# A change to a kernel

A Trainium2 kernel in Tile for eight cores. Each change is traced through the code before it is run; then its result is given, and at the end why.

## The inputs

From the reference program:

~~~python
D_MODEL = 1024
BATCH = 1
SEQ = 512
DEPTH = 2
CTX_LEN = 256
GRID_W = 64
N_MIXERS = 3
E_BRANCH = 2 * D_MODEL
MLA_HEADS = D_MODEL // 64
MLA_NOPE = 128
MLA_ROPE = 64
MLA_V = 128
MLA_WIDTH = MLA_HEADS * MLA_V
MLA_Q_RANK = D_MODEL // 4
MLA_KV_RANK = D_MODEL // 8
MLA_SPLITS = (MLA_Q_RANK, MLA_Q_RANK + MLA_KV_RANK, MLA_Q_RANK + MLA_KV_RANK + MLA_ROPE)
MLA_IN = MLA_Q_RANK + MLA_KV_RANK + MLA_ROPE + MLA_WIDTH
ROPE_BASE = 10000.0
Q_BLOCK = 128
S5_GROUP = 16
S5_GROUPS = E_BRANCH // S5_GROUP
S5_STATE = 64
S5_CHUNK = 128
DT_MIN = 0.001
DT_MAX = 0.1
CONV_WIDTH = 31
CONV_PAD = CONV_WIDTH // 2
DEEPNORM_ALPHA = (2.0 * DEPTH) ** 0.25
DEEPNORM_BETA = (8.0 * DEPTH) ** -0.25
NORM_EPS = 1e-6
kernel_name = "hybrid_mla_s5_conformer_dit_block"
~~~

## The kernel

This version passes the check below. Parts that the changes do not touch are left out, as marked.

~~~python
import math
import numpy as np
import concourse.bass as bass
from concourse import mybir
from concourse.masks import make_identity
BF = mybir.dt.bfloat16
F32 = mybir.dt.float32
ALU = mybir.AluOpType
AF = mybir.ActivationFunctionType
AX = mybir.AxisListType
ALL8 = ("core_a", "core_b", "hbm")
RG = [list(range(8))]
SCALE = 192.0 ** -0.5
ALPHA = 4.0 ** 0.25
# ... lines 15 to 22 stand in the diff
        "ctx": (None, ALL8, None),
        "w_mod": (None, None, ALL8),
        "b_mod": (None, ALL8),
        "mla_w_uq": (None, None, ALL8),
        "mla_w_uk": (None, None, ALL8, None),
# ... lines 28 to 67 left out
LIFE = dict(
    crow=0, bmrow=0, gnb=0, krtab=0, wdn=0, wm0=0, csil=0, crem=0, mmine0=0, xT=0, hf32=0, hh=0, hl=0, ssq=0, sqj=0, rst=0, qk=0,
    rt=0, snd=0, ctab=1, wrot=2, wrope=2, wuq=1, wuk=1, wT=1, wabs=2, qtab=2, wga=1, HA=1, qa=3, qf=3, qp=3, r1=2, r2=2, G=3, ckn=3, oT=3, vT=4, wuv=3,
    pe=3, pt=3, nm=3, sm=3, rs=3, gT=3, VG=4, wm1=3, cs=3, mmine1=3, wout0=4, xp=8, gtb0=4, gr0=4, sel=5, st=4, mv=4, rs0=4, h2s=5,
    lngb=5, gr1=7, us=6, U=7, Vb=6, W=6, Z=6, rta=6, rtb=6, xa0=6, xa1=6, xa2=6, xa3=6,
    X=7, Win=6, CA=7, Tt=7, Ct=6, St=6, dec=6, yg=7, ysn=8, YG=8, wu=6, wg=8, wgl=8, H2=8, xrow=0, bgrow=8,
    lamr=0, ldt=0, LT=3, y17=3, f17=3, t17=3, m17=3, yk=3, tk=3, s17=3, c17=3, brawr=5, brawi=5, crwr=5, crwi=5, bt=5, drow=5,
# ... lines 75 to 80 stand in the diff
    return LIFE.get(name, 3 if name.startswith("p_") else 5 if name.startswith("px") else 99)
def _top(name):
    return _life(name) >= 4 and name not in ("wout0", "wout1", "wgl", "H2", "YG", "OG") or name.startswith("p_")
class Arena:
    def __init__(self, pool, size):
        self.pool, self.size, self.placed, self.stage, self.rings = pool, size, [], 0, {}
    def sb(self, shape, dt, name, life=None, top=None):
        if life is None:
            life = _life(name)
        n = 1
        for d in shape[1:]:
            n *= d
        n = -(-n * (4 if dt == F32 else 2) // 32) * 32
        busy = [(o, m) for o, m, b in sorted(self.placed) if b >= self.stage]
        if _top(name) if top is None else top:
            off = self.size - n
            for o, m in sorted(busy, key=lambda e: -(e[0] + e[1])):
                if off < o + m and off + n > o:
                    off = o - n
        else:
            off = 0
            for o, m in busy:
                if off + n > o and off < o + m:
                    off = o + m
        assert 0 <= off and off + n <= self.size, (name, off, n, self.stage)
        self.placed.append((off, n, life))
        return self.pool.tile(shape, dt, name=name, offset=off)
    def tile(self, shape, dt, name, tag=None, bufs=2):
        tag = tag or name
        r = self.rings.setdefault(tag, [0, []])
        if len(r[1]) < bufs:
            r[1].append(self.sb(shape, dt, name=tag if bufs == 1 else f"{tag}{len(r[1])}", life=_life(tag), top=_top(tag)))
        t = r[1][r[0] % bufs]
        r[0] += 1
        return t
def kernel(tc, ins, outs):
    E = mybir.EngineType
    with tc.sbuf_pool(name="const", bufs=1) as cp, tc.psum_pool(name="ps", bufs=2) as ps, \
            tc.tile_pool(name="dram", bufs=1, space=bass.MemoryType.DRAM) as dr, \
            tc.manual_schedule(engines={E.PE, E.DVE, E.Activation, E.Pool, E.SP}):
        _body(tc, ins, outs, cp, ps, dr)
def _body(tc, ins, outs, cp, ps, dr):
    nc = tc.nc
    out = outs[0]
    V, S, P, T = nc.vector, nc.scalar, nc.gpsimd, nc.tensor
# ... lines 126 to 130 left out
    wk = Arena(cp, 206 * 1024)
    sb = wk.sb
    def psS():
        return ps.tile([128, 1024], F32, name="psS", tag="S", bufs=3)
    def psM(dt=F32):
        return ps.tile([128, 512 if dt == F32 else 1024], dt, name="psM" + ("f" if dt == F32 else "b"), tag="M")
# ... lines 137 to 139 left out
    def exchange(*pieces, stream=None):
        dsts = [b[0] for p in pieces for b in p]
        with tc.collective(replica_groups=RG, shared_outs=dsts, sems=len(pieces), stream=stream) as cc:
            incs = []
            for sem, piece in zip(cc.sems, pieces):
                inc = 0
                for dst, src, pat, kind in piece:
                    inc += cc.remote_dma_broadcast_einops(dst, src, remote_sem=sem, **{kind: pat})
# ... lines 148 to 150 left out
    LD = nc.sync.dma_start
# ... lines 152 to 161 left out
    cst = sb([128, 417], F32, "cst")
# ... lines 163 to 174 left out
    idb = sb([128, 128], BF, "idb")
# ... lines 176 to 181 left out
    V.tensor_copy(out=idf[:], in_=idb[:])
# ... lines 183 to 185 left out
    def warm(n, ring=None):
        w = (ring or psM)()
        for _ in range(n):
            T.matmul(w[:, 0:512], zero[:, 0:128], zero[:], start=True, stop=True)
    def rsqrt_eps(o, i, p):
        P.tensor_scalar(out=o, in0=i, scalar1=EPS, scalar2=None, op0=ALU.add)
        P.tensor_tensor(out=o, in0=o, in1=nhalf[0:p, :].to_broadcast([p, o.shape[1]]), op=ALU.pow)
# ... lines 193 to 199 left out
    V.tensor_copy(out=cs[:, 0, :], in_=pm[:, 0:16])
    V.tensor_tensor(out=crem[:, 0, :], in0=pm[:, 0:16], in1=cs[:, 0, :], op=ALU.subtract)
    V.tensor_copy(out=cs[:, 1, :], in_=crem[:, 0, :])
    V.tensor_tensor(out=cs[:, 2, :], in0=crem[:, 0, :], in1=cs[:, 1, :], op=ALU.subtract)
# ... lines 204 to 206 left out
    V.tensor_copy(out=bmT[:], in_=pmb[:, 0:6])
    box = {}
    prep = s5_prep(nc, tc, locals())
    def run(units, n=1000):
        for _ in range(min(n, len(units))):
            units.pop(0)()
# ... lines 213 to 221 left out
        V.tensor_reduce(out=mine[:], in_=pm[:, 0:18].rearrange("p (t s c) -> p t c s", t=3, s=3), axis=AX.X, op=ALU.add)
# ... lines 223 to 229 left out
        V.tensor_scalar(out=sc1[:], in0=mods[l][:, 8:16, :], scalar1=1.0, scalar2=None, op0=ALU.add)
        mgs[l] = sb([128, 8, 2], BF, f"mg{l}")
        P.tensor_copy(out=mgs[l][:], in_=mods[l][:, 16:24, :])
        return mods[l], sc1
    sent = mod_send(0)
    after(LD(out=wdn[:, 4:8], in_=kpn(ins["mla_w_in"][0, 512:1024, 0:448])), box.get("gate", sent))
# ... lines 236 to 253 left out
    V.tensor_copy(out=xT[:].rearrange("p k t -> p (k t)"), in_=pxb[:, 0:768])
# ... lines 255 to 269 left out
        V.tensor_tensor(out=hl[:, sl, :], in0=hf32[:, sl, :], in1=hh[:, sl, :], op=ALU.subtract)
# ... lines 271 to 284 left out
    V.tensor_copy(out=wrope[:].rearrange("p k (h n) -> p k h n", h=2), in_=wuq[:].rearrange("p k (h n) -> p k h n", h=2)[:, :, :, 128:192])
# ... lines 286 to 288 left out
    for h in range(2):
        pb = psM(BF)
        T.transpose(pb[:, 0:128], wuk[:, h, :], idb[:])
        for kt in range(2):
            T.transpose(pb[:, 128 + 128 * kt:256 + 128 * kt], wuq[:, kt, 192 * h:192 * h + 128], idb[:])
        wtp.append(pb)
# ... lines 295 to 300 left out
        V.tensor_copy(out=wT[:, h].rearrange("p a c -> p (a c)"), in_=wtp[h][:, 0:384])
        if h == 0:
            rsqrt_eps(rst[:], ssq[:], 96)
    warm(WARMC, psS)
    pws = []
    pws_ = psS()
    for h in range(2):
        pw = pws_[:, 512 * h:512 * h + 512]
        for kt in range(2):
            T.matmul(pw[:, 128 * kt:128 * kt + 128], wT[:, h, 1 + kt, :], wT[:, h, 0, :], start=True, stop=True)
        pwv = pw[:, 0:256].rearrange("p (k c) -> p k c", k=2)
        pws.append(pwv)
    def gate_rows(l):
        mg = mgs[l]
        pg = psM(BF)
        for k in range(8):
            T.transpose(pg[0:2, 128 * k:128 * k + 128], mg[:, k, :], idb[:])
# ... lines 318 to 321 left out
    P.tensor_copy(out=sel[:, 0:64], in_=idb[0:2, 0:1].to_broadcast([2, 64]))
    P.tensor_copy(out=sel[:, 64:96], in_=idb[0:2, 1:2].to_broadcast([2, 32]))
    warm(WARMB)
# ... lines 325 to 329 left out
    V.tensor_tensor(out=rt[:, 0, :], in0=pD[0:96, 384:448], in1=krtab[:, 0:64], op=ALU.mult)
    V.tensor_tensor(out=rt1[:, :, 0, :], in0=krp[:, :, 1, :], in1=ksn[:, :, 0, :], op=ALU.mult)
    V.tensor_tensor(out=rt1[:, :, 1, :], in0=krp[:, :, 0, :], in1=ksn[:, :, 1, :], op=ALU.mult)
    V.scalar_tensor_tensor(out=qk[:, 0:256], in0=pD[0:96, 0:256], scalar=rst[:, 0:1], in1=gnb[:, 0:256], op0=ALU.mult, op1=ALU.mult)
    V.tensor_tensor(out=qk[:, 384:512].rearrange("p (a b) -> p a b", a=2),
                    in0=rt[:, 0:1, :].to_broadcast([96, 2, 64]), in1=rt[:, 1:2, :].to_broadcast([96, 2, 64]), op=ALU.add)
    V.scalar_tensor_tensor(out=qk[:, 256:384], in0=pD[0:96, 256:384], scalar=rst[:, 1:2], in1=gnb[:, 256:384], op0=ALU.mult, op1=ALU.mult)
    pT = psM()
# ... lines 338 to 340 left out
    for b0 in (0, 2):
# ... lines 342 to 346 left out
        ss = snd[:, b0:b0 + 2].rearrange("p b h t -> p (b h) t")
        gg = G[:, b0:b0 + 2].rearrange("p b h t -> p (b h) t")
        gpieces.append([
            (gg[:, :, 0:512].rearrange("p k (r t) -> p k r t", r=8), ss[:, :, 0:64], "R p k t -> S p k R t", "repeat"),
# ... lines 351 to 356 stand in the diff
    Crow = {ri: sb([128, 4, 64], BF, "crw" + ri) for ri in "ri"}
    first = True
    for ri, nm in (("r", "re"), ("i", "im")):
        bv = Braw[ri][:].rearrange("p (e j) i -> p e j i", j=2)
        src = ins["s5_b_" + nm][0].rearrange("d (q r j) p i -> r j p (d q) i", r=2, j=2)
# ... lines 362 to 367 left out
        LD(out=Crow[ri][:], in_=ins["s5_c_" + nm][0].rearrange("d (h g) o p -> (g o) (d h) p", h=2))
    drow = sb([2, 128], BF, "drow")
    LD(out=drow[:].rearrange("j (q i) -> j q i", i=16), in_=ins["s5_d"][0, :].rearrange("(q j i) -> j q i", j=2, i=16))
    box.update(Braw=Braw, Crow=Crow, drow=drow)
    xlat = sb([128, 512], BF, "xlat")
    xctx = sb([128, 256], BF, "xctx")
    for hf in range(2):
        LD(out=xlat[64 * hf:64 * hf + 64, :], in_=ins["x"][0][:, 512 * hf:512 * hf + 512])
    for q in range(4):
        LD(out=xctx[32 * q:32 * q + 32, :], in_=ins["ctx"][0][:, 256 * q:256 * q + 256])
    wuv = sb([128, 2, 128], BF, "wuv")
    LD(out=wuv[:], in_=ins["mla_w_uv"][0])
    LD(out=wm[1][:], in_=kpn(ins["w_mod"][1]))
    wout0 = sb([128, 16, 1024], BF, "wout0")
    for hf in range(8):
        LD(out=wout0[:, 2 * hf:2 * hf + 2, :], in_=kpn(ins["mla_w_out"][0, 256 * hf:256 * hf + 256, :]))
# ... lines 384 to 386 left out
        V.scalar_tensor_tensor(out=wabs[:, h, :, 1, :], in0=pwv, scalar=SCALE, in1=wabs[:, h, :, 0, :], op0=ALU.mult, op1=ALU.subtract)
    qtab = sb([128, 2, 8, 64], F32, "qtab")
    def qtab_fill():
        for g in range(4):
# ... lines 391 to 396 stand in the diff
            gtb0 = sb([128, 768], BF, "gtb0")
            pg = psS()
            for hf in range(2):
                T.matmul(pg[64 * hf:64 * hf + 64, 0:512], sel[:, 0:64], gr0[:, 512 * hf:512 * hf + 512], start=True, stop=True)
            for q in range(4):
                T.matmul(pg[32 * q:32 * q + 32, 512:768], sel[:, 64:96], gr0[:, 256 * q:256 * q + 256], start=True, stop=True, tile_position=(0, 32 * q))
            S.activation(out=gtb0[:], in_=pg[:, 0:768], func=AF.Copy)
        pg = psS()
        for lo, hi in ((0, 512), (512, 768)):
# ... lines 406 to 413 stand in the diff
    T.transpose(pb[:, 0:16], lnrow[:], idb[0:16, 0:16])
    lnT = sb([128, 16], F32, "lnT")
    V.tensor_copy(out=lnT[:], in_=pb[:, 0:16])
    wk.stage = 2
# ... lines 418 to 421 left out
    def qproj(h):
        pq.append(psS())
        for i, (wh, gh) in enumerate([(0, 0), (0, 1), (1, 0)]):
            for kt in range(2):
                for lo, hi in ((0, 512), (512, 768)):
                    T.matmul(pq[h][:, lo:hi], wabs[:, h, kt, wh, :], G[:, kt, gh, lo:hi], start=(i == 0 and kt == 0), stop=(i == 2 and kt == 1))
# ... lines 428 to 437 stand in the diff
        for kt in range(2):
            T.matmul(pr2[:], wrot[:, 2 * kt:2 * kt + 2].rearrange("p h a b i -> p (h a b i)"), G[:, kt, hl_, 0:512],
                     start=(hl_ == 0 and kt == 0), stop=(hl_ == 1 and kt == 1))
    for hl_ in range(2):
# ... lines 442 to 445 left out
    ckn = sb([128, 6, 128], BF, "ckn")
    pb = psM(BF)
    for kt in range(6):
        T.transpose(pb[:, 128 * kt:128 * kt + 128], G[:, 2, 0, 128 * kt:128 * kt + 128], idb[:])
    r1 = sb([128, 512], F32, "r1")
    r2 = sb([128, 512], F32, "r2")
    V.tensor_tensor(out=r2[:], in0=pr2[:], in1=qtab[:, 1].rearrange("p a b -> p (a b)"), op=ALU.mult)
    V.tensor_tensor(out=r1[:], in0=pr[:, 0:512], in1=qtab[:, 0].rearrange("p a b -> p (a b)"), op=ALU.mult)
    V.tensor_tensor(out=r1[:], in0=r1[:], in1=r2[:], op=ALU.add)
    S.activation(out=qf[:, 0, :], in_=pr[:, 0:768], func=AF.Copy, scale=SCALE)
    S.activation(out=qp[:, 0, :], in_=r1[:], func=AF.Copy)
    V.scalar_tensor_tensor(out=qf[:, 1, :], in0=pr[:, 0:768], scalar=SCALE, in1=qf[:, 0, :], op0=ALU.mult, op1=ALU.subtract)
# ... lines 458 to 465 stand in the diff
    VG = sb([128, 2, 8, 96], BF, "VG")
    pvs = {}
    def vproj(sl, w):
        pvs[w] = pv = psS()
        for h in range(2):
            T.matmul(pv[:, 512 * h:512 * h + w], wuv[:, h, :], oT[:, h, sl], start=True, stop=True)
    def vgate(sl, w, hs):
        V.tensor_tensor(out=vT[:, hs, sl], in0=pvs[w][:].rearrange("p (h t) -> p h t", h=2)[:, hs, 0:w], in1=gT[:, hs, sl], op=ALU.mult)
# ... lines 474 to 479 stand in the diff
            if lo < lo0:
                continue
            po = t["S"][h][:, lo:hi]
            T.matmul(po, qa[:, h, 0, qs], G[:, 2, 0, lo:hi], start=True, stop=False)
            T.matmul(po, qa[:, h, 0, qs], G[:, 2, 1, lo:hi], start=False, stop=False)
            T.matmul(po, qa[:, h, 1, qs], G[:, 2, 0, lo:hi], start=False, stop=False)
    def qk_rope(t):
        qs, lo0 = t["qs"], t["lo"]
        for lo, hi, qr in ((0, 512, qp), (512, 768, qf)):
            if lo < lo0:
                continue
            for i, (a, b) in enumerate(((0, 0), (0, 1), (1, 0))):
                for h in range(2):
                    hp = slice(64 * h, 64 * h + 64)
                    T.matmul(t["S"][h][:, lo:hi], qr[hp, a, qs], G[hp, 3, b, lo:hi], start=False, stop=(i == 2))
    def tmax(t):
        t["pe"] = wk.tile([128, 2, 768], BF, name="pe", tag="pe", bufs=3)
        t["nm"] = wk.tile([128, 2], F32, name="nm", tag="nm", bufs=3)
        t["sm"] = wk.tile([128, 2], F32, name="sm", tag="sm", bufs=3)
        t["rs"] = wk.tile([128, 2], F32, name="rs", tag="rs", bufs=3)
        for h in range(2):
            V.tensor_reduce(out=t["nm"][:, h:h + 1], in_=t["S"][h][:, t["lo"]:768], axis=AX.X, op=ALU.max, negate=True)
    def texp(t, h):
        S.activation(out=t["pe"][:, h, t["lo"]:768], in_=t["S"][h][:, t["lo"]:768], func=AF.Exp, bias=t["nm"][:, h:h + 1], scale=1.0,
                     accum_out=t["sm"][:, h:h + 1])
    def tnorm(t, h):
        p = t["pe"][:, h, t["lo"]:768]
        V.reciprocal(out=t["rs"][:, h:h + 1], in_=t["sm"][:, h:h + 1])
        V.tensor_scalar(out=p, in0=p, scalar1=t["rs"][:, h:h + 1], scalar2=None, op0=ALU.mult)
    def trans(t):
        lo = t["lo"]
        t["pt"] = pt = wk.tile([128, 2, 768], BF, name="pt", tag="pt", bufs=2)
        for h in range(2):
            pb = psM(BF)
            for kt in range(lo // 128, 6):
                T.transpose(pb[:, 128 * kt:128 * kt + 128], t["pe"][:, h, 128 * kt:128 * kt + 128], idb[:])
            if h == 0 and t is not tiles[5]:
                V.tensor_copy(out=pt[:, h, lo:768], in_=pb[:, lo:768])
            else:
                S.activation(out=pt[:, h, lo:768], in_=pb[:, lo:768], func=AF.Copy)
    def pv_(t):
        po = psM()
        k0 = t["lo"] // 128
        for kt in range(k0, 6):
            T.matmul(po[:, 0:256], ckn[:, kt, :], t["pt"][:, :, 128 * kt:128 * kt + 128], start=(kt == k0), stop=(kt == 5))
        S.activation(out=oT[:, :, t["qs"]], in_=po[:, 0:256].rearrange("p (h q) -> p h q", h=2), func=AF.Copy)
    tiles = [dict(qs=slice(128 * qi, 128 * qi + 128), lo=(0 if qi < 4 else 512)) for qi in range(6)]
    for i in range(7):
        cur = tiles[i] if i < 6 else None
        prv = tiles[i - 1] if 1 <= i < 7 else None
# ... lines 530 to 565 stand in the diff
                vgate(LAT, 512, slice(h, h + 1))
            vsend(LAT, slice(0, 64))
# ... lines 568 to 603 stand in the diff
    def moments(q):
# ... lines 605 to 613 stand in the diff
        T.matmul(q["pst"][:, 0:2], q["pair"], q["mv"][:], start=True, stop=True)
    def rstd(q):
        q["ms"] = ms = sb([128, 4], F32, "ms" + q["nm"])
        V.tensor_copy(out=ms[:, 0:2], in_=q["pst"][:, 0:2])
        V.scalar_tensor_tensor(out=ms[:, 2:3], in0=ms[:, 0:1], scalar=ms[:, 0:1], in1=ms[:, 1:2], op0=ALU.mult, op1=ALU.subtract)
        V.tensor_scalar(out=ms[:, 2:3], in0=ms[:, 2:3], scalar1=-1.0, scalar2=EPS, op0=ALU.mult, op1=ALU.add)
        P.tensor_tensor(out=ms[:, 3:4], in0=ms[:, 2:3], in1=nhalf[:], op=ALU.pow)
    def normed(q):
        q["xn"] = sb([128, q["n"]], BF, "xn" + q["nm"])
        V.tensor_scalar(out=q["xn"][:], in0=q["xp"][:], scalar1=q["ms"][:, 0:1], scalar2=q["ms"][:, 3:4], op0=ALU.subtract, op1=ALU.mult)
        q["h2"] = sb([128, q["J"], q["m"], q["w"]], BF, "h2" + q["nm"])
    hpieces = []
    def modulate(q, j0):
        n, w, J, m, c = q["n"], q["w"], q["J"], q["m"], q["c"]
        kv = lambda t: t[:].rearrange("p (i j) c -> p j i c", i=m)[:, j0:j0 + 2, :, c:c + 1].to_broadcast([128, 2, m, w])
        ph = psM(BF)
        for j in range(2):
            T.transpose(ph[:, 128 * j:128 * j + 128], q["xn"][:, 128 * (j0 + j):128 * (j0 + j) + 128], idb[:])
        phv = ph[:, 0:256].rearrange("p (j i t) -> p j i t", j=2, i=m)
        if j0 == 0:
            hm = sb([128, 2, m, w], F32, "hm" + q["nm"])
            V.tensor_tensor(out=hm[:], in0=phv, in1=kv(Am), op=ALU.mult)
            V.tensor_tensor(out=q["h2"][:, 0:2], in0=hm[:], in1=kv(Bm), op=ALU.add)
        else:
            for j in range(2):
                for i in range(m):
                    k = J * i + j0 + j
# ... lines 641 to 659 stand in the diff
    normed(con)
# ... lines 661 to 670 stand in the diff
    bgrow = sb([4, 128], BF, "bgrow")
    lnh = sb([128, 4, 512], BF, "lnh")
    for l in range(2):
        for i, nm in enumerate(("ln_g", "ln_b")):
            for h in range(2):
                LD(out=lnh[64 * h:64 * h + 64, 2 * l + i, :], in_=ins[nm][l:l + 1, 512 * h:512 * h + 512].to_broadcast([64, 512]))
# ... lines 677 to 679 left out
    for q in range(4):
        rows = slice(512 * q, 512 * q + 512)
        LD(out=wgl[:, 4 * q:4 * q + 4, 0:256], in_=kpn(ins["s5_w_glu"][0, rows, bass.ds(pid * 256, 256)]))
        LD(out=wgl[:, 4 * q:4 * q + 4, 256:512], in_=kpn(ins["s5_w_glu"][0, rows, bass.ds(pid * 256 + 2048, 256)]))
    wk.stage = 5
    usel = sb([128, 2, 1152], BF, "usel")
    P.memset(usel[:], 0.0)
    for w in range(2):
        P.tensor_copy(out=usel[:, w, :].rearrange("p (s x) -> p s x", x=144)[:, :, 0:16], in_=cst[:, 257 + 16 * w:273 + 16 * w].unsqueeze(1).to_broadcast([128, 8, 16]))
    sel1 = sb([2, 128], BF, "sel1")
    P.tensor_copy(out=sel1[:], in_=idb[0:2, 0:1].to_broadcast([2, 128]))
    wk.stage = 6
    s5_main(nc, tc, locals(), box)
def s5_prep(nc, tc, L):
    V, S, P, T = nc.vector, nc.scalar, nc.gpsimd, nc.tensor
    sb, wk, psM, psS = L["sb"], L["wk"], L["psM"], L["psS"]
    idb, cst, lamr, ldt, box = (L[k] for k in ("idb", "cst", "lamr", "ldt", "box"))
    LD, dr = L["LD"], L["dr"]
    act_table = L["act_table"]
    g = {}
    def w1(shape, dt, name):
        return wk.tile(shape, dt, name=name, tag=name, bufs=1)
    def n16(nm):
# ... lines 703 to 708 stand in the diff
    def raw():
        P.tensor_copy(out=lamr[64:96, :], in_=ldt[64:96, :].to_broadcast([32, 64]))
        act_table(AF.Exp)
        pb = psM(BF)
        for h in range(2):
            T.transpose(pb[64 * h:64 * h + 64, 0:96], lamr[:], idb[0:96, 0:96])
        g["LT"] = LT = w1([128, 3, 16], F32, "LT")
        for h in range(2):
            src = pb[64 * h:64 * h + 64, 0:96].rearrange("p (a q r j) -> p a q r j", q=4, r=2, j=2)[:, :, :, h, :]
            V.tensor_copy(out=LT[64 * h:64 * h + 64].rearrange("p c (d q j) -> p (c d) q j", d=2, q=4), in_=src)
        lr, dt, da, tt, f, tmp = (n16(s) for s in ("lr", "dt", "da", "tt", "f", "t1"))
        V.tensor_scalar(out=lr[:], in0=LT[:, 0, :], scalar1=-1e-4, scalar2=None, op0=ALU.min)
        S.activation(out=dt[:], in_=LT[:, 2, :], func=AF.Exp)
    def scan_angles():
        LT, lr, dt, da, tt, f, tmp = (g[k] for k in ("LT", "lr", "dt", "da", "tt", "f", "t1"))
        tt_(da[:], lr[:], dt[:], ALU.mult)
        V.scalar_tensor_tensor(out=tt[:], in0=LT[:, 1, :], scalar=1.0 / (2.0 * math.pi), in1=dt[:], op0=ALU.mult, op1=ALU.mult)
        reduce_turns(f[:], tt[:], tmp[:])
        ea, th, sn, sh2, cs = (n16(s) for s in ("ea", "th", "sn", "sh2", "cs"))
        y17, f17, t17, m17, s17, c17 = (w1([128, 16, 17], F32, s) for s in ("y17", "f17", "t17", "m17", "s17", "c17"))
        g.update(y17=y17, f17=f17, t17=t17, m17=m17, s17=s17, c17=c17)
        j17 = cst[:, 96:113].unsqueeze(1).to_broadcast([128, 16, 17])
        S.activation(out=th[:], in_=da[:], func=AF.Tanh, scale=0.5)
        S.activation(out=ea[:], in_=da[:], func=AF.Exp)
        P.tensor_tensor(out=m17[:], in0=da[:].unsqueeze(2).to_broadcast([128, 16, 17]), in1=j17, op=ALU.mult)
        P.tensor_tensor(out=y17[:], in0=f[:].unsqueeze(2).to_broadcast([128, 16, 17]), in1=j17, op=ALU.mult)
        S.activation(out=m17[:], in_=m17[:], func=AF.Exp)
# ... lines 736 to 738 left out
    def chunk_angles():
        y17, f17, t17, m17, s17, c17 = (g[k] for k in ("y17", "f17", "t17", "m17", "s17", "c17"))
        reduce_turns(f17[:], y17[:], t17[:])
        g["yk"] = yk = w1([128, 16, 48], F32, "yk")
        g["tk"] = w1([128, 16, 48], F32, "tk")
        for d in range(2):
            P.tensor_tensor(out=yk[:, 8 * d:8 * d + 8, :], in0=f17[:, 8 * d:8 * d + 8, 16:17].to_broadcast([128, 8, 48]),
                            in1=cst[:, 48 * d:48 * d + 48].unsqueeze(1).to_broadcast([128, 8, 48]), op=ALU.mult)
        S.activation(out=s17[:], in_=f17[:], func=AF.Sin, scale=TWO_PI)
        S.activation(out=c17[:], in_=f17[:], func=AF.Sin, scale=TWO_PI / 2)
        box["dec"] = dec = sb([128, 2, 2, 2, 192], F32, "dec")
        for h in range(2):
            for ri in range(2):
                V.tensor_copy(out=dec[:, :, h, ri].rearrange("p d (g k) -> p d g k", k=48),
                              in_=m17[:].rearrange("p (d g) j -> p d g j", d=2)[:, :, 4 * h:4 * h + 4, 16:17].to_broadcast([128, 2, 4, 48]))
        V.memset(dec[:, 0].rearrange("p h r (g k) -> p (h r g) k", k=48)[:, :, 0:1], 0.0)
        V.memset(dec[:, 1].rearrange("p h r (g k) -> p (h r g) k", k=48)[:, :, 47:48], 0.0)
    def powers():
        yk, tk, m17, s17, c17, sh2, cs, ea, th, sn, lr, LT, tmp = (g[k] for k in ("yk", "tk", "m17", "s17", "c17", "sh2", "cs", "ea", "th", "sn", "lr", "LT", "t1"))
        reduce_turns(yk[:], yk[:], tk[:])
        box["Ct"] = sb([128, 2, 384], BF, "Ct")
        box["St"] = St = sb([128, 2, 2, 384], BF, "St")
        S.activation(out=St[:, :, 0].rearrange("p d (g k) -> p d g k", k=48), in_=yk[:].rearrange("p (d g) k -> p d g k", d=2), func=AF.Sin, scale=TWO_PI)
        S.activation(out=St[:, :, 1].rearrange("p d (g k) -> p d g k", k=48), in_=yk[:].rearrange("p (d g) k -> p d g k", d=2), func=AF.Sin, scale=-TWO_PI)
        S.activation(out=tk[:], in_=yk[:], func=AF.Sin, scale=TWO_PI / 2)
        V.tensor_tensor(out=c17[:], in0=c17[:], in1=c17[:], op=ALU.mult)
        V.tensor_scalar(out=c17[:], in0=c17[:], scalar1=-2.0, scalar2=1.0, op0=ALU.mult, op1=ALU.add)
        g["Pp"] = Pp = w1([128, 2, 16, 17], BF, "Pp")
        V.tensor_tensor(out=Pp[:, 0], in0=m17[:], in1=c17[:], op=ALU.mult)
        V.tensor_tensor(out=Pp[:, 1], in0=m17[:], in1=s17[:], op=ALU.mult)
        em1, nre, nim, den, fre, fim = (n16(s) for s in ("em1", "nre", "nim", "den", "fre", "fim"))
        tt_(sh2[:], sh2[:], sh2[:], ALU.mult)
        tt_(nim[:], ea[:], sn[:], ALU.mult)
        tt_(den[:], lr[:], lr[:], ALU.mult)
        tt_(tmp[:], LT[:, 1, :], LT[:, 1, :], ALU.mult)
        tt_(den[:], den[:], tmp[:], ALU.add)
        V.scalar_tensor_tensor(out=em1[:], in0=ea[:], scalar=1.0, in1=th[:], op0=ALU.add, op1=ALU.mult)
        V.tensor_scalar(out=cs[:], in0=sh2[:], scalar1=-2.0, scalar2=1.0, op0=ALU.mult, op1=ALU.add)
        V.tensor_tensor(out=nre[:], in0=em1[:], in1=cs[:], op=ALU.mult)
        V.scalar_tensor_tensor(out=nre[:], in0=sh2[:], scalar=-2.0, in1=nre[:], op0=ALU.mult, op1=ALU.add)
        V.reciprocal(out=den[:], in_=den[:])
    def factor():
        tk, lr, LT, tmp, nre, nim, den, fre, fim = (g[k] for k in ("tk", "lr", "LT", "t1", "nre", "nim", "den", "fre", "fim"))
        Braw = box["Braw"]
        li = LT[:, 1, :]
        tt_(fre[:], nre[:], lr[:], ALU.mult)
        tt_(tmp[:], nim[:], li, ALU.mult)
        tt_(fre[:], fre[:], tmp[:], ALU.add)
        tt_(fre[:], fre[:], den[:], ALU.mult)
        tt_(fim[:], nim[:], lr[:], ALU.mult)
        tt_(tmp[:], nre[:], li, ALU.mult)
        tt_(fim[:], fim[:], tmp[:], ALU.subtract)
        tt_(fim[:], fim[:], den[:], ALU.mult)
        g["BB"] = BB = w1([128, 2, 16, 16], BF, "BB")
        bt = w1([128, 2, 16, 16], F32, "bt")
        fr_ = fre[:].unsqueeze(2).to_broadcast([128, 16, 16])
        fi_ = fim[:].unsqueeze(2).to_broadcast([128, 16, 16])
# ... lines 796 to 804 stand in the diff
        tk = g["tk"]
# ... lines 806 to 811 stand in the diff
            pb = psM(BF)
            for h in range(2):
                for b in range(4):
                    T.transpose(pb[64 * h:64 * h + 64, 128 * b:128 * b + 128], Crow[ri][:, b, :], idb[:])
            for h in range(2):
                src = pb[64 * h:64 * h + 64, 0:512].rearrange("p (b q r x) -> p b q r x", b=4, q=2, r=2)[:, :, :, h, :]
                dst = CC[64 * h:64 * h + 64, a, :].rearrange("p (b q x) -> p b q x", b=4, q=2)
# ... lines 819 to 825 stand in the diff
            g0 = 8 * d + 4 * hg
            S.activation(out=t[:], in_=g["Pp"][:, a, g0:g0 + 4, :].unsqueeze(3).to_broadcast([128, 4, 17, 16]), func=AF.Copy)
            Px.setdefault((d, hg), []).append(t)
        return f
    px = [powers_wide(d, hg, a) for d, hg in blocks for a in range(2)]
    def ca_first(d, hg, ri, c):
        def f():
            if "CA" not in box:
                box["CA"] = sb([128, 2, 2, 8, 17, 16], BF, "CA")
            CC = g["CC"]
            cb = CC[:, c, 128 * d + 64 * hg:128 * d + 64 * hg + 64].rearrange("p (g o) -> p g o", g=4).unsqueeze(2).to_broadcast([128, 4, 17, 16])
            g["ta"] = wk.tile([128, 4, 17, 16], BF, name="pa", tag="pa", bufs=3)
            V.tensor_tensor(out=g["ta"][:], in0=Px[d, hg][0][:], in1=cb, op=ALU.mult)
        return f
    def ca_second(d, hg, ri, c):
        def f():
            CC, ta = g["CC"], g["ta"]
            cb = CC[:, c, 128 * d + 64 * hg:128 * d + 64 * hg + 64].rearrange("p (g o) -> p g o", g=4).unsqueeze(2).to_broadcast([128, 4, 17, 16])
            tb = wk.tile([128, 4, 17, 16], BF, name="pb", tag="pb", bufs=3)
            V.tensor_tensor(out=tb[:], in0=Px[d, hg][1][:], in1=cb, op=ALU.mult)
            for h2 in range(2):
                g2 = slice(2 * h2, 2 * h2 + 2)
                P.tensor_tensor(out=box["CA"][:, d, ri, 4 * hg + 2 * h2:4 * hg + 2 * h2 + 2], in0=ta[:, g2], in1=tb[:, g2], op=ALU.add)
        return f
    ca = []
# ... lines 851 to 870 stand in the diff
                    gp = 2 * q + j0
                    T.matmul(pk[32 * q:32 * q + 32, 256 * d:256 * d + 256],
# ... lines 873 to 878 stand in the diff
        S.activation(out=Kc[:, j0, 14::-1, :], in_=k1[:, 1:16, :], func=AF.Copy)
        kt = w1([128, 2, 16], F32, f"kt{j0}")
        S.activation(out=kt[:], in_=pk[:, 0:512].rearrange("p (d l o) -> p d l o", d=2, o=16)[:, :, 0, :], func=AF.Copy)
        P.tensor_tensor(out=kt[:, 0, :], in0=kt[:, 0, :], in1=dI[:, j0, :], op=ALU.add)
        P.tensor_tensor(out=Kc[:, j0, 15, :], in0=kt[:, 0, :], in1=kt[:, 1, :], op=ALU.add)
        LD(out=kd[:, j0], in_=Kc[:, j0].rearrange("p l o -> p (l o)"))
    def tt_load():
        kd = g["kd"]
        box["Tt"] = Tt = sb([128, 2, 16, 256], BF, "Tt")
        kv = kd[:].rearrange("q j i w -> i (q j) w")
# ... lines 889 to 892 left out
    win_v, win_p = [], []
    def win_unit(d, hg, ri):
        a1, a2 = (0, 1) if ri == 0 else (1, 0)
        key = (d, hg, ri)
        def prod(i, a):
            def f(E=V):
                if "Win" not in box:
                    box["Win"] = sb([128, 2, 2, 2, 8, 128], BF, "Win")
                    g["nidb"] = w1([128, 128], BF, "nidb")
                    V.tensor_scalar(out=g["nidb"][:], in0=idb[:], scalar1=-1.0, scalar2=None, op0=ALU.mult)
                BB = g["BB"]
                px = Px[d, hg][i]
                px = px[:, :, 15::-1, :] if d == 0 else px[:, :, 0:16, :]
                t = wk.tile([128, 4, 16, 16], BF, name=f"pw{i}", tag=f"pw{i}", bufs=8)
                g[key, i] = t
                E.tensor_tensor(out=t[:], in0=px, in1=BB[:, a, 8 * d + 4 * hg:8 * d + 4 * hg + 4, :].unsqueeze(2).to_broadcast([128, 4, 16, 16]), op=ALU.mult)
            return f
        def comb():
            def f(E=S):
                ta, tb = g[key, 0], g[key, 1]
                pw = psS()
                for sbk in range(2):
                    for q in range(4):
                        o = 512 * sbk + 128 * q
                        for t_, i_ in ((ta, idb), (tb, g["nidb"] if ri == 0 else idb)):
                            T.matmul(pw[:, o:o + 128], t_[:, q, 8 * sbk:8 * sbk + 8, :].rearrange("p s i -> p (s i)"), i_[:],
                                     start=(t_ is ta), stop=(t_ is tb))
                dst = box["Win"][:, d, ri, :, 4 * hg:4 * hg + 4].rearrange("p s g c -> p s (g c)")
                src = pw[:].rearrange("p (s x) -> p s x", s=2)
                if E is V:
                    V.tensor_copy(out=dst, in_=src)
                else:
                    S.activation(out=dst, in_=src, func=AF.Copy)
# ... lines 926 to 937 stand in the diff
    idb, idf, cst, H2, wu, wg, wgl, bgrow = (L[k] for k in ("idb", "idf", "cst", "H2", "wu", "wg", "wgl", "bgrow"))
    xres, msl, gate_rows, sel1, lnh, out, warm, act_table, nhalf = (L[k] for k in ("xpl", "msl", "gate_rows", "sel1", "lnh", "out", "warm", "act_table", "nhalf"))
    exchange, LD, after, ins, usel = (L[k] for k in ("exchange", "LD", "after", "ins", "usel"))
    Win, CA, Tt, Ct, St, dec = (pr[k] for k in ("Win", "CA", "Tt", "Ct", "St", "dec"))
    uT = sb([128, 2, 768], BF, "uT")
    U = sb([128, 16, 128], BF, "U")
    pus = [psM() for _ in range(2)]
    combs = L["prep"]["win_p"]
    for ks in (range(0, 4), range(4, 8)):
# ... lines 947 to 949 left out
        combs.pop(0)(S)
    pc = psS()
# ... lines 952 to 955 left out
    V.tensor_copy(out=uT[:, 1, 256:768], in_=pus[1][:])
    S.activation(out=uT[:, :, 0:256], in_=pc[:, 0:512].rearrange("p (b t) -> p b t", b=2), func=AF.Copy)
    combs.pop(0)(V)
    combs.pop(0)(S)
# ... lines 960 to 964 left out
    pU2 = [psS(), psS()]
    pU = [pU2[i][:, 512 * j:512 * j + 512] for i in range(2) for j in range(2)]
    def select(b):
        for w in range(2):
            for s in range(8):
                for r in range(4):
                    rows = slice(32 * r, 32 * r + 32)
                    T.matmul(pU[r][:, 192 * b + 96 * w:192 * b + 96 * w + 96], usel[rows, w, 128 * s:128 * s + 128], uT[rows, b, s::8],
                             start=(s == 0), stop=(s == 7), tile_position=(32 * r, 0))
        for r in range(4):
            dst = U[:].rearrange("p (b r w) m -> p b r w m", b=2, r=4)[:, b, r, :, 0:96]
            src = pU[r][:, 192 * b:192 * b + 192].rearrange("p (w m) -> p w m", w=2)
            if r < 2 and b == 0:
                V.tensor_copy(out=dst, in_=src)
            else:
                S.activation(out=dst, in_=src, func=AF.Copy)
        P.tensor_copy(out=U[:, 8 * b:8 * b + 8, 96:128], in_=U[:, 8 * b:8 * b + 8, 0:32])
# ... lines 982 to 985 left out
    def inputs(h):
        for d in range(2):
            if d == 0:
                Vbs[h] = sb([128, 2, 2, 192], BF, f"Vb{h}")
            pv = psM()
            for ri in range(2):
# ... lines 992 to 1030 left out
        E.tensor_tensor(out=rot[h][:], in0=Vbs[h][:, :, ::-1, :], in1=St[:, :, :, 192 * h:192 * h + 192], op=ALU.mult)
# ... lines 1032 to 1036 left out
        V.tensor_tensor(out=a0[:], in0=Vbs[h][:], in1=Ct[:, :, cols].unsqueeze(2).to_broadcast([128, 2, 2, 192]), op=ALU.mult)
        V.tensor_tensor(out=W[:], in0=a0[:], in1=rot[h][:], op=ALU.add)
# ... lines 1039 to 1070 left out
        V.transpose(out=ysn[:, h, :].rearrange("p (n t) -> p t n", t=16), in_=ygs[h][:].rearrange("p t j o -> p t (j o)"))
# ... lines 1072 to 1088 left out
    wk.stage = 7
    sg = sb([128, 2, 512], BF, "sg")
    for b in range(2):
        P.tensor_tensor(out=ths[b][:], in0=ths[b][:], in1=gqs[b][:], op=ALU.mult)
        P.tensor_tensor(out=sg[:, b, :], in0=ths[b][:], in1=gqs[b][:], op=ALU.add)
    wk.stage = 8
    pb = psM(BF)
    T.transpose(pb[:, 0:4], bgrow[:], idb[0:4, 0:4])
    bg = sb([128, 4], F32, "bg")
    V.tensor_copy(out=bg[:, 0:2], in_=pb[:, 0:2])
    V.tensor_scalar(out=bg[:, 2:4], in0=pb[:, 2:4], scalar1=0.5, scalar2=None, op0=ALU.mult)
    xra = sb([128, 2, 512], BF, "xra")
    V.tensor_scalar(out=xres[:], in0=xres[:], scalar1=msl[:, 0:1], scalar2=msl[:, 3:4], op0=ALU.subtract, op1=ALU.mult)
    V.tensor_tensor(out=xres[:], in0=xres[:], in1=lnh[:, 0, :], op=ALU.mult)
    V.tensor_tensor(out=xres[:], in0=xres[:], in1=lnh[:, 1, :], op=ALU.add)
    S.activation(out=xra[:, 0, :], in_=xres[:], func=AF.Copy, scale=ALPHA)
    V.scalar_tensor_tensor(out=xra[:, 1, :], in0=xres[:], scalar=ALPHA, in1=xra[:, 0, :], op0=ALU.mult, op1=ALU.subtract)
    for k in range(16):
        (P if k in (3, 7) else V).tensor_tensor(out=wout1[k // 4][:, k % 4, :], in0=wout1[k // 4][:, k % 4, :], in1=gtb1[:], op=ALU.mult)
# ... lines 1108 to 1128 left out
        V.scalar_tensor_tensor(out=za[:], in0=zcols(b, 0, 512), scalar=bg[:, b:b + 1], in1=sg[:, b, :], op0=ALU.add, op1=ALU.mult)
# ... lines 1130 to 1134 left out
    wk.stage = 9
    po = psM()
# ... lines 1137 to 1143 left out
    st = sb([128, 6], F32, "st1")
    V.bn_stats(out=st[:], in_=po[:])
    mv = sb([128, 2], F32, "mv1")
    V.bn_aggr(out=mv[:], in_=st[:])
    V.scalar_tensor_tensor(out=mv[:, 1:2], in0=mv[:, 0:1], scalar=mv[:, 0:1], in1=mv[:, 1:2], op0=ALU.mult, op1=ALU.add)
# ... lines 1149 to 1151 left out
    V.tensor_copy(out=ms[:, 0:2], in_=pst[:, 0:2])
    V.scalar_tensor_tensor(out=ms[:, 2:3], in0=ms[:, 0:1], scalar=ms[:, 0:1], in1=ms[:, 1:2], op0=ALU.mult, op1=ALU.subtract)
    V.tensor_scalar(out=ms[:, 2:3], in0=ms[:, 2:3], scalar1=-1.0, scalar2=EPS, op0=ALU.mult, op1=ALU.add)
    P.tensor_tensor(out=ms[:, 3:4], in0=ms[:, 2:3], in1=nhalf[:], op=ALU.pow)
# ... lines 1156 to 1170 left out
~~~

## The check

Each version is built for the chip and then run in the instruction-level simulator with its race detector on. The run must end, and the outputs must be finite and agree with the reference within bounds. A version can fail by a data race, a semaphore race, a deadlock, NaN or inf, wrong values, a read of memory that it has not written, or a refusal by the build. The simulator fills memory that was never written with NaN and refuses most reads of bytes that still belong to an earlier tile. Tile gives a tile its slot at its first write; tiles of one tag take their slots in the order in which the code first writes them, while other ready work may be reordered; a deadlock over slots is found when the kernel is built.

## Change 1, to the kernel above

~~~diff
--- before.py
+++ after.py
@@ -15,8 +15,8 @@
 EPS = 1e-6
 TWO_PI = 2.0 * math.pi * (1.0 - 1e-6)
 MAGIC = 1.5 * 2.0 ** 23
-WARMA, WARM0, WARMB, WARMC, WARM1, WARM2 = 0, 8, 4, 1, 4, 2
-PUMP_A, PUMP_O, PUMP_Q = ((1, 0, 1), (1, 1, 1), (1, 1, 1), (1, 2, 1), (1, 2, 1), (0, 0, 0)), 6, 3
+WARMA, WARM0, WARMB, WARMC, WARM2 = 0, 8, 4, 1, 4
+PUMP_A, PUMP_O, PUMP_Q = ((1, 1, 1), (1, 1, 1), (1, 1, 1), (1, 2, 1), (1, 2, 1), (0, 0, 0)), 3, 1
 def input_shard_spec():
     return {
         "x": (None, ALL8, None),
@@ -75,6 +75,8 @@
 )
 LIFE.update(rta=6, W=6, Z=6, xa=6, xb=6, Vb0=6, Vb1=6, rta0=6, rta1=6, W0=6, W1=6, Z0=6, Z1=6, xa0=6, xa1=6, xb0=6, xb1=6, Vb00=6, Vb01=6, Vb10=6, Vb11=6, rtb0=6, rtb1=6, rtb2=6, rtb3=6, yg0=7, yg1=7, dI=5, mg0=1, mg1=6, hm=5, xn=5, gr0=2, uT=6, usel=6, xres=8, sel1=8, pw0=5, pw1=5, pw=5, nidb=5, lnrow=1)
 LIFE.update(xlat=4, xctx=4, xpl=8, xpc=4, xnl=5, xnc=5, h2l=5, h2c=5, hml=5, hmc=5, msl=8, msc=5, stl=4, stc=4, mvl=4, mvc=4)
+LIFE.update({n: 3.5 for n in ("oT", "pe", "pt", "ckn", "wuv", "nm", "sm", "rs", "gT")})
+LIFE.update({n: 2 for n in ("y17", "f17", "t17", "yk", "tk", "s17", "c17", "m17")})
 for _n in ("Pp", "BB", "CC", "Bbd", "px", "pa", "pb", "dcol", "Kc", "kt0", "kt1"):
     LIFE[_n] = 5
 def _life(name):
@@ -351,6 +353,7 @@
             (gg[:, :, 512:768].rearrange("p k (r t) -> p k r t", r=8), ss[:, :, 64:96], "R p k t -> S p k R t", "repeat"),
         ])
     exchange(*gpieces, stream="g")
+    prep["powers"]()
     gr0 = gate_rows(0)
     wk.stage = 1
     Braw = {ri: sb([128, 16, 16], BF, "braw" + ri) for ri in "ri"}
@@ -391,6 +394,9 @@
             r = slice(32 * g, 32 * g + 32)
             src = (ctab[r, :, 0:8].unsqueeze(3) if g % 2 == 0 else ctab[r].unsqueeze(2)).to_broadcast([32, 2, 8, 64])
             P.tensor_copy(out=qtab[r], in_=src)
+    qtab_fill()
+    prep["factor"]()
+    prep["scan_cos"]()
     gT = sb([128, 2, 768], BF, "gT")
     for h in range(2):
         if h == 1:
@@ -406,8 +412,8 @@
             for k in range(8):
                 T.matmul(pg[:, lo:hi], wga[:, k, 128 * h:128 * h + 128], HA[:, k, lo:hi], start=(k == 0), stop=(k == 7))
         if h == 0:
-            prep["powers"]()
-            qtab_fill()
+            prep["px"][0]()
+            prep["px"][1]()
         S.activation(out=gT[:, h, :], in_=pg[:, 0:768], func=AF.Silu)
     act_table(AF.Exp)
     pb = psM(BF)
@@ -428,10 +434,11 @@
     def qsplit(h):
         S.activation(out=qa[:, h, 0, :], in_=pq[h][:, 0:768], func=AF.Copy)
         V.tensor_tensor(out=qa[:, h, 1, :], in0=pq[h][:, 0:768], in1=qa[:, h, 0, :], op=ALU.subtract)
-    prep["factor"]()
-    prep["scan_cos"]()
+    run(prep["pw"], 4)
     qproj(0)
     qsplit(0)
+    prep["px"][2]()
+    prep["px"][3]()
     pr = psS()
     pr2 = psM()
     for hl_ in range(2):
@@ -458,8 +465,10 @@
     V.tensor_tensor(out=qp[:, 1, :], in0=r1[:], in1=qp[:, 0, :], op=ALU.subtract)
     qsplit(1)
     S.activation(out=ckn[:].rearrange("p k c -> p (k c)"), in_=pb[:, 0:768], func=AF.Copy)
-    prep["px"][0]()
-    prep["px"][1]()
+    prep["px"][4]()
+    prep["px"][5]()
+    prep["c_mat"]()
+    run(prep["work"], PUMP_O)
     wk.stage = 3
     oT = sb([128, 2, 768], BF, "oT")
     vT = sb([128, 2, 768], BF, "vT")
@@ -474,6 +483,22 @@
     def vsend(sl, dst):
         exchange([(VG[:, :, :, dst], vT[:, :, sl].rearrange("p h (s t) -> p h s t", s=8), "R p h S t -> S p h R t", "rearrange")], stream="v")
     LAT, CTX = slice(0, 512), slice(512, 768)
+    parts = []
+    for nm, m, x_, gt_, pair, tok, dst in (("l", 2, xlat, gtb0[:, 0:512], cst[:, 129:257], slice(0, 64), slice(256, 768)),
+                                           ("c", 4, xctx, gtb0[:, 512:768], cst[:, 289:417], slice(64, 96), slice(0, 256))):
+        n, w = 1024 // m, 128 // m
+        parts.append(dict(nm=nm, m=m, n=n, w=w, x=x_, gt=gt_, pair=pair, tok=tok, dst=dst, c=len(parts), J=n // 128))
+    lat, con = parts
+    def project(q, k0, k1):
+        n, w = q["n"], q["w"]
+        if k0 == 0:
+            q["po"] = psS()
+        po = q["po"]
+        for k in range(k0, k1):
+            h, r = k // 8, k % 8
+            for i in range(q["m"]):
+                T.matmul(po[w * i:w * i + w, 0:n], VG[:, h, r, q["tok"]], wout0[:, 2 * r + h, n * i:n * i + n],
+                         start=(k == 0), stop=(k == 15), skip_group_check=True, tile_position=(0, w * i))
     def qk_nope(t, h):
         qs, lo0 = t["qs"], t["lo"]
         for lo, hi in ((0, 512), (512, 768)):
@@ -530,36 +555,39 @@
         if cur:
             cur["S"] = [psS()]
             qk_nope(cur, 0)
-            if i == 0:
-                prep["c_mat"]()
             cur["S"].append(psS())
             qk_nope(cur, 1)
-            run(prep["ca"], PUMP_A[i][0])
+            run(prep["work"], PUMP_A[i][0])
         if prv:
             tnorm(prv, 0)
             tnorm(prv, 1)
         if cur:
             qk_rope(cur)
-            run(prep["ca"], PUMP_A[i][1])
+            run(prep["work"], PUMP_A[i][1])
         if 2 <= i < 7:
             pv_(tiles[i - 2])
         if cur:
             tmax(cur)
             texp(cur, 0)
             texp(cur, 1)
+        if i == 6:
+            wk.stage = 3.5
+            prep["taps_mm"](0)
         if prv:
             trans(prv)
+        if i == 6:
+            prep["taps_mm"](1)
+            prep["taps_out"](0)
         if i == 0:
             mod_send(1)
         if cur:
-            run(prep["ca"], PUMP_A[i][2])
-        if i < 3:
-            prep["px"][2 * i + 2]()
-            prep["px"][2 * i + 3]()
+            run(prep["work"], PUMP_A[i][2])
+        if i == 0:
+            prep["px"][6]()
+            prep["px"][7]()
         if i == 6:
-            warm(WARM2, psS)
             pv_(tiles[5])
-            prep["taps"](0)
+            project(lat, 0, 3)
         if i == 5:
             vproj(LAT, 512)
             for h in range(2):
@@ -568,36 +596,20 @@
     vproj(CTX, 256)
     vgate(CTX, 256, slice(0, 2))
     vsend(CTX, slice(64, 96))
+    prep["taps_out"](1)
+    project(lat, 3, 16)
     m1, sc1 = mod_recv(1)
     Am = sb([128, 8, 2], F32, "Am")
     Bm = sb([128, 8, 2], F32, "Bm")
     V.tensor_tensor(out=Am[:], in0=sc1[:], in1=lnT[:, 0:8].unsqueeze(2).to_broadcast([128, 8, 2]), op=ALU.mult)
     V.tensor_tensor(out=Bm[:], in0=sc1[:], in1=lnT[:, 8:16].unsqueeze(2).to_broadcast([128, 8, 2]), op=ALU.mult)
     V.tensor_tensor(out=Bm[:], in0=Bm[:], in1=m1[:, 0:8, :], op=ALU.add)
-    prep["taps"](1)
     wk.stage = 4
     wu = sb([128, 8, 256], BF, "wu")
     LD(out=wu[:], in_=kpn(ins["s5_w_in"][0, :, bass.ds(pid * 256, 256)]))
     prep["tt_load"]()
-    pool_units = prep["win_v"][13:]
-    del prep["win_v"][13:]
-    for _ in range(2):
-        pool_units.pop(0)(P)
-    run(prep["win_v"], PUMP_O)
+    run(prep["work"])
     H2 = sb([128, 8, 768], BF, "H2")
-    parts = []
-    for nm, m, x_, gt_, pair, tok, dst in (("l", 2, xlat, gtb0[:, 0:512], cst[:, 129:257], slice(0, 64), slice(256, 768)),
-                                           ("c", 4, xctx, gtb0[:, 512:768], cst[:, 289:417], slice(64, 96), slice(0, 256))):
-        n, w = 1024 // m, 128 // m
-        parts.append(dict(nm=nm, m=m, n=n, w=w, x=x_, gt=gt_, pair=pair, tok=tok, dst=dst, c=len(parts), J=n // 128))
-    def project(q):
-        n, w = q["n"], q["w"]
-        q["po"] = po = psS()
-        for h in range(2):
-            for r in range(8):
-                for i in range(q["m"]):
-                    T.matmul(po[w * i:w * i + w, 0:n], VG[:, h, r, q["tok"]], wout0[:, 2 * r + h, n * i:n * i + n],
-                             start=(h == 0 and r == 0), stop=(h == 1 and r == 7), skip_group_check=True, tile_position=(0, w * i))
     def gated(q):
         q["xp"] = sb([128, q["n"]], F32, "xp" + q["nm"])
         V.tensor_tensor(out=q["xp"][:], in0=q["po"][:, 0:q["n"]], in1=q["gt"], op=ALU.mult)
@@ -605,9 +617,11 @@
         xp, mv = q["xp"], sb([128, 2], F32, "mv" + q["nm"])
         q["mv"] = mv
         V.scalar_tensor_tensor(out=xp[:], in0=q["x"][:], scalar=ALPHA, in1=xp[:], op0=ALU.mult, op1=ALU.add)
-        st = sb([128, 6], F32, "st" + q["nm"])
+        q["st"] = st = sb([128, 6], F32, "st" + q["nm"])
         V.bn_stats(out=st[:], in_=xp[:])
-        V.bn_aggr(out=mv[:], in_=st[:])
+    def spread(q):
+        mv = q["mv"]
+        V.bn_aggr(out=mv[:], in_=q["st"][:])
         V.scalar_tensor_tensor(out=mv[:, 1:2], in0=mv[:, 0:1], scalar=mv[:, 0:1], in1=mv[:, 1:2], op0=ALU.mult, op1=ALU.add)
     def pair_up(q):
         q["pst"] = psM()
@@ -641,19 +655,18 @@
                     S.activation(out=q["h2"][:, j0 + j, i, :], in_=phv[:, j, i, :], func=AF.Identity, scale=Am[:, k, c:c + 1], bias=Bm[:, k, c:c + 1])
         dst = H2[:, m * j0:m * j0 + 2 * m, q["dst"]]
         hpieces.append([(dst.rearrange("p k (r t) -> p k r t", r=8), q["h2"][:, j0:j0 + 2].rearrange("p j i t -> p (j i) t"), "R p k t -> S p k R t", "repeat")])
-    lat, con = parts
-    project(lat)
-    run(prep["win_p"], 1)
-    project(con)
+    project(con, 0, 16)
     gated(lat)
     moments(lat)
+    spread(lat)
     pair_up(lat)
+    run(prep["win_p"], 2)
     gated(con)
-    run(prep["win_p"], 1)
     rstd(lat)
     moments(con)
+    normed(lat)
+    spread(con)
     pair_up(con)
-    normed(lat)
     rstd(con)
     modulate(lat, 0)
     modulate(lat, 2)
@@ -661,10 +674,8 @@
     modulate(con, 0)
     exchange(*hpieces, stream="g")
     xpl, msl = lat["xp"], lat["ms"]
-    for f in pool_units:
-        f(P)
-    run(prep["win_v"])
-    run(prep["win_p"], 2)
+    run(prep["win_p"], PUMP_Q)
+    warm(WARM2)
     wk.stage = 5
     wg = sb([128, 8, 256], BF, "wg")
     wgl = sb([128, 16, 512], BF, "wgl")
@@ -703,6 +714,7 @@
         g[nm] = w1([128, 16], F32, "p_" + nm)
         return g[nm]
     tt_ = lambda o, a, b, op: P.tensor_tensor(out=o, in0=a, in1=b, op=op)
+    vt_ = lambda o, a, b, op: V.tensor_tensor(out=o, in0=a, in1=b, op=op)
     def reduce_turns(o, y, t):
         V.tensor_scalar(out=t, in0=y, scalar1=MAGIC, scalar2=MAGIC, op0=ALU.add, op1=ALU.subtract)
         V.tensor_tensor(out=o, in0=y, in1=t, op=ALU.subtract)
@@ -796,9 +808,9 @@
         g["Bbd"] = Bbd = w1([128, 2, 16, 2, 16], BF, "Bbd")
         P.memset(Bbd[:], 0.0)
         for ri, (a1, a2, op) in enumerate((("r", "i", ALU.subtract), ("i", "r", ALU.add))):
-            tt_(bt[:, 0], Braw[a1][:], fr_, ALU.mult)
-            tt_(bt[:, 1], Braw[a2][:], fi_, ALU.mult)
-            tt_(BB[:, ri], bt[:, 0], bt[:, 1], op)
+            vt_(bt[:, 0], Braw[a1][:], fr_, ALU.mult)
+            vt_(bt[:, 1], Braw[a2][:], fi_, ALU.mult)
+            vt_(BB[:, ri], bt[:, 0], bt[:, 1], op)
             for h in range(2):
                 P.tensor_copy(out=Bbd[64 * h:64 * h + 64, ri, :, h, :], in_=BB[64 * h:64 * h + 64, ri])
     def scan_cos():
@@ -806,6 +818,7 @@
         P.tensor_tensor(out=tk[:], in0=tk[:], in1=tk[:], op=ALU.mult)
         P.tensor_scalar(out=box["Ct"][:].rearrange("p d (g k) -> p (d g) k", k=48), in0=tk[:], scalar1=-2.0, scalar2=1.0, op0=ALU.mult, op1=ALU.add)
     def c_mat():
+        skip_gain()
         Crow = box["Crow"]
         g["CC"] = CC = w1([128, 3, 256], BF, "CC")
         for a, ri in enumerate("ri"):
@@ -819,7 +832,7 @@
                 V.tensor_scalar(out=dst, in0=src, scalar1=(1.0 if a == 0 else -1.0), scalar2=None, op0=ALU.mult)
         V.tensor_scalar(out=CC[:, 2, :], in0=CC[:, 0, :], scalar1=-1.0, scalar2=None, op0=ALU.mult)
     Px = {}
-    blocks = [(d, hg) for d in range(2) for hg in range(2)]
+    blocks = [(d, hg) for hg in range(2) for d in range(2)]
     def powers_wide(d, hg, a):
         def f():
             t = w1([128, 4, 17, 16], BF, f"px{d}{hg}{a}")
@@ -851,20 +864,20 @@
     for d, hg in blocks:
         for ri, (c1, c2) in enumerate(((0, 1), (1, 2))):
             ca += [ca_first(d, hg, ri, c1), ca_second(d, hg, ri, c2)]
-    def taps(j0):
-        drow, CA, Bbd = box["drow"], box["CA"], g["Bbd"]
-        if j0 == 0:
-            pb = psM(BF)
-            T.transpose(pb[:, 0:2], drow[:], idb[0:2, 0:2])
-            dcol = w1([128, 2], F32, "dcol")
-            V.tensor_copy(out=dcol[:], in_=pb[:, 0:2])
-            g["dI"] = w1([128, 2, 16], F32, "dI")
-            for j in range(2):
-                V.tensor_scalar(out=g["dI"][:, j, :], in0=cst[:, 113:129], scalar1=dcol[:, j:j + 1], scalar2=None, op0=ALU.mult)
-            g["Kc"] = w1([128, 2, 31, 16], BF, "Kc")
-            g["kd"] = dr.tile([8, 2, 16, 496], BF, name="kd")
-        dI, Kc, kd = g["dI"], g["Kc"], g["kd"]
-        pk = psS()
+    def skip_gain():
+        drow = box["drow"]
+        pb = psM(BF)
+        T.transpose(pb[:, 0:2], drow[:], idb[0:2, 0:2])
+        dcol = w1([128, 2], F32, "dcol")
+        V.tensor_copy(out=dcol[:], in_=pb[:, 0:2])
+        g["dI"] = w1([128, 2, 16], F32, "dI")
+        for j in range(2):
+            V.tensor_scalar(out=g["dI"][:, j, :], in0=cst[:, 113:129], scalar1=dcol[:, j:j + 1], scalar2=None, op0=ALU.mult)
+        g["Kc"] = w1([128, 2, 31, 16], BF, "Kc")
+        g["kd"] = dr.tile([8, 2, 16, 496], BF, name="kd")
+    def taps_mm(j0):
+        CA, Bbd = box["CA"], g["Bbd"]
+        g["pk", j0] = pk = psS()
         for d in range(2):
             for ri in range(2):
                 for q in range(4):
@@ -873,6 +886,8 @@
                              Bbd[:, ri, 8 * d + gp].rearrange("p a i -> p (a i)"),
                              CA[:, d, ri, gp, 0:16, :].rearrange("p t o -> p (t o)"),
                              start=(ri == 0), stop=(ri == 1), tile_position=(0, 32 * q))
+    def taps_out(j0):
+        dI, Kc, kd, pk = g["dI"], g["Kc"], g["kd"], g["pk", j0]
         k0 = pk[:, 0:256].rearrange("p (l o) -> p l o", o=16)
         k1 = pk[:, 256:512].rearrange("p (l o) -> p l o", o=16)
         S.activation(out=Kc[:, j0, 16:31, :], in_=k0[:, 1:16, :], func=AF.Copy)
@@ -926,12 +941,14 @@
             return f
         win_v.extend([prod(0, a1), prod(1, a2)])
         win_p.append(comb())
-    for hg in range(2):
-        for d in range(2):
-            for ri in range(2):
-                win_unit(d, hg, ri)
-    return dict(px=px, raw=raw, scan_angles=scan_angles, chunk_angles=chunk_angles, powers=powers, factor=factor, c_mat=c_mat, ca=ca, taps=taps,
-                win_v=win_v, win_p=win_p, tt_load=tt_load, scan_cos=scan_cos)
+    for d, hg in blocks:
+        for ri in range(2):
+            win_unit(d, hg, ri)
+    on = lambda f, E: lambda: f(E)
+    work = ca[0:8] + [on(f, P) for f in win_v[4:6]] + win_v[6:8] + ca[8:16] + win_v[8:16]
+    pw = win_v[0:4]
+    return dict(px=px, raw=raw, scan_angles=scan_angles, chunk_angles=chunk_angles, powers=powers, factor=factor, c_mat=c_mat, taps_mm=taps_mm, taps_out=taps_out,
+                work=work, pw=pw, win_p=win_p, tt_load=tt_load, scan_cos=scan_cos)
 def s5_main(nc, tc, L, pr):
     V, S, P, T = nc.vector, nc.scalar, nc.gpsimd, nc.tensor
     sb, wk, psM, psS = L["sb"], L["wk"], L["psM"], L["psS"]
~~~

### Trace

1. The hunks in order.
- Constants: WARM1 dropped, WARM2 4, PUMP_A changed, PUMP_O 3, PUMP_Q 1.
- LIFE: attention buffers 3.5, angle buffers 2.
- `powers` moves to stage 0. `qtab_fill`, `factor` and `scan_cos` move before gT.
- px[0..1] go to the gate loop. `pw`, px[2..5], `c_mat` and three work units go to stage 2.
- `parts` and `project(q, k0, k1)` are defined earlier.
- Attention loop: `work` replaces `ca`, stage 3.5 is set at i=6, and taps split into `taps_mm` and `taps_out` (tag S).
- After the loop: `project(lat, 3, 16)`, then `run(prep["work"])`.
- `moments` is split into `moments` and `spread`; the `win_p` runs become 2 and PUMP_Q.
- s5_prep: `vt_` on VectorE, `skip_gain`, `blocks` reordered, `work` and `pw` lists built.

2. Does `powers` at stage 0 find its inputs? It needs yk, m17, s17 and c17, written by `chunk_angles`, whose call is in left-out lines. The printed code does not decide that. Its tiles Ct, St and Pp have lives 6, 6 and 5. tk has life 2 and its last reader is `scan_cos` at stage 1. `factor` now follows `box.update(Braw=...)`. These readers close.

3. Are the new operands legal? `vt_` takes SBUF sources in bt, Braw and BB, all legal on VectorE. `on(f, P)` runs `tensor_tensor` on SBUF px and BB. GpSimd cannot touch PSUM (the Trainium skill, PSUM), and neither unit has a PSUM operand. The last-trip copies out of `pk` are S.activation into kt or Kc; P reads only kt. Closed.

4. Is each wide power written before use? `blocks` is (0,0), (1,0), (0,1), (1,1). px[0..1] make (0,0) before `pw`, which is win_v[0:4], both units of (0,0). px[2..3] make (1,0), px[4..5] make (0,1), and px[6..7] make (1,1) at i=0. `work` is 8 ca + 2 GpSimd products + 2 VectorE products + 8 ca + 8 products = 28. Indices 0..2 run first and index 3..5 at i=0, so the first (1,1) entry, index 16, is later. `c_mat` precedes index 0, so CC is ready. Closed.

5. Is CA complete at `taps_mm(0)`? PUMP_O gives 3. Trips i=0, 1, 2 add 3 each (12), i=3 and i=4 add 4 each (20), and i=5 adds 0. The last ca unit is index 19. All 20 are issued before i=6. The final `run` takes the other 8. Each of pw0 and pw1 receives 8 products for a ring of 8, so none is overwritten before its comb. Closed.

6. Can tag S lock with three slots? At i=5, S5a and S5b take two and vproj(LAT) the third. At i=6, taps 0 follows S5a's `texp`, taps 1 follows S5b's, and lat `po` follows vgate(LAT). vproj(CTX) needs taps 0, whose readers in `taps_out(0)` are already issued. con `po` needs the slot of taps 1 or of vproj(CTX), read by `taps_out(1)` and vgate(CTX) earlier. The slots for the three combs are freed by readers issued before them, such as vgate(CTX), gated(lat) and gated(con). Every waited reader precedes its waiter in the code, so no cycle appears. On tag M, skip_gain waits for pr2, whose reader (r2) is already issued.

7. Does splitting `project` break accumulation? lat runs k=0..2 then 3..15, start only at k=0 and stop only at k=15. Its n=512 fills one bank, with i at partitions 0 and 64. pv_(5) and vproj(CTX) use other tiles, so other banks. `first_mm` clears only its own bank and written quadrants (the Trainium skill, PSUM). The early part reads VG tokens 0:64; the CTX exchange writes 64:96, disjoint, and LAT's exchange needs nothing from CTX. Closed.

8. Are lifetimes cut too early at 3.5? ckn, pe, pt, oT, wuv and gT are the buffers still read at i=6 and in vproj(CTX), and all have life 3.5. G, qa, qf and qp end with i=5. xlat, xctx and gtb0 have life 4. Closed.

9. Space: Win (16384 bytes) and some product tiles (2048 each) arrive earlier, when G, pe and pt are still live. A rough stage 3 sum of recoverable tiles is about 203 thousand of 210944 bytes. Allocations are left out, so an exact total cannot be formed. A refusal is possible, not shown.

10. Is every part of Win written? Each comb writes `box["Win"][:, d, ri, :, 4 * hg:4 * hg + 4]`; `win_p` gets one comb for each of 4 blocks times 2 ri, 8 in all. Before the change, `run(prep["win_p"], 1)` ran twice and `run(prep["win_p"], 2)` once, making 4. s5_main then pops once per trip of its two-trip `ks` loop, then `combs.pop(0)(V)` and `combs.pop(0)(S)`, making 4. The total is 8, exact.

11. After the change there is `run(prep["win_p"], 2)` and `run(prep["win_p"], PUMP_Q)` with PUMP_Q = 1, so 3. The s5_main pops are unchanged: the first trip takes index 3, the second 4, then V takes 5 and S takes 6. Index 7 remains: block (1,1), ri=1, which is Win[:, 1, 1, :, 4:8]. Its products are made by the last two work units, but no printed line transposes them into Win. Lines 960 to 964 and 982 to 985 are left out, and a drain of the list there would close this; the old exact count of 8 left such a drain nothing to do.

12. What follows? s5_main takes Win whole and its input matmuls serve both directions and components, though those lines are left out. That part of Win would hold unwritten bytes, which the simulator fills with NaN. PE reading them meets the fault in every schedule.

13. Weighing: data order, rings, banks and lifetimes close. The space total and the call of `chunk_angles` stay open. The strongest finding is the comb count, 7 of 8 on the printed lines. The forecast is a read of a never-written part of Win, with a real chance that a left-out line drains the list and the version passes.

Verdict before the run: it reads memory that it has not written, or goes out of bounds (chance of passing: 42 in 100).

### Result

The version read memory that it had not written, or went out of bounds.

~~~text
concourse.bass_interp.WorkerFailure: Worker process crashed during simulation: 1 (exit code 1), 2 (exit code 1), 3 (exit code 1), 4 (exit code 1), 5 (exit code 1), 6 (exit code 1), 7 (exit code 1), 8 (exit code 1)
Worker 1 raised RuntimeError: Attempt to read data for sbuf tensor Win_561 (id: 104) accessed memory that's uninitialized
(The other workers' errors are in this exception's `raised`, and on stderr.)
~~~

## Trying a fix

Steps 10 and 11 found it: `Win_561` is the tile `Win`, and only 2 + 1 + 4 = 7 of its 8 combs are printed, so `Win[:, 1, 1, :, 4:8]` stays unwritten. The `PUMP_Q` call must run two combs, leaving exactly four for the unchanged pops in `s5_main`.

~~~diff
--- before.py
+++ after.py
@@ -675,5 +675,5 @@
     exchange(*hpieces, stream="g")
     xpl, msl = lat["xp"], lat["ms"]
-    run(prep["win_p"], PUMP_Q)
+    run(prep["win_p"], 2)
     warm(WARM2)
     wk.stage = 5
~~~

Two runs of two combs plus the four pops write all eight parts of `Win`. The added early comb is index 3; its products are win_v[6:8], already issued in `work`, and its tag S slot is emptied by its own copy. Space is unchanged. What remains is a fault that this read hid: wrong values, a race, or the last product tiles, of life 5, being read at stage 6, which the kernel before the change also did. Chance of passing: 84 in 100.

The patched version passed the check.

The run confirms the count: with four combs early and four in `s5_main`, every part of `Win` is written, and no hidden fault showed (not run on a chip). The patch cures the fault and gives up nothing of the change except the setting of `PUMP_Q`, which no printed line now reads. Setting that constant to 2 is another place to mend. The product tiles of life 5, read at stage 6, gave no fault.

## Why change 1 failed

The rule is a count in the code: `win_p` holds one comb for each block and component, and each comb is the only printed writer of its part of `Win`, so the takes in both functions must add up to the list's length. Before the change they did, with 1 + 1 + 2 early and four late. A chip would be harmed as well, because that quarter of one component's weights would be leftover SBUF contents (not run; the lines that read `Win` are left out).

The trace in hindsight. The forecast of the trace was right; steps 10 and 11 decided it. Step 2 is wrong that `chunk_angles` writes `m17`: it only reads that tile, which `scan_angles` fills. Step 3 is wrong that `vt_` takes a source in `BB`: it writes `BB` and reads `bt`, `Braw`, `fre` and `fim`, all in SBUF. Step 3's "P reads only kt" is false, since the GpSimd add in `taps_out` also reads `dI`; that tile comes from `w1` and lies in SBUF, so the step's conclusion stands. Step 8's list of buffers is short: `tnorm` at i=6 also uses `sm` and `rs`, which have life 3.5, and `vT` is still read and has life 4, so no lifetime is cut. Step 12's "in every schedule" rested on left-out matmul lines; the message bears out the read. The failing run settles the doubt over a drain in the left-out lines: none reaches the last comb before the read. It also settles the space question of step 9, since the build went through. The `chunk_angles` call of step 2, and that of `scan_angles`, which is not printed either, are settled by the patched version, which has the same lines and passed.

To carry over. When a change alters how many units are taken from a work list in several places, add up every take, those in the later function included, and compare with the number the list holds.
